# A change to a kernel

A Trainium2 kernel in raw Bass. Each change is traced through the code before it is run; then its result is given, and at the end why.

## The inputs

From the reference program:

~~~python
D_MODEL = 1024
BATCH = 1
SEQ = 512
DEPTH = 1
CHUNK = 64
N_META = 16
Q_BLOCK = 128
N_PAD = Q_BLOCK - N_META
PREFIX = N_PAD + N_META
MIX_WIDTH = D_MODEL
RET_HEADS = 4
RET_DV = (MIX_WIDTH // 2) // RET_HEADS
RET_DK = RET_DV // 2
FOX_HEADS = 8
FOX_DH = (MIX_WIDTH // 2) // FOX_HEADS
D_FF = 2816
CONV_W = 3
ROPE_BASE = 10000.0
EPS = 1e-6
NEG = -1e30
RET_QK = RET_HEADS * RET_DK
RET_V = RET_HEADS * RET_DV
FOX_W = FOX_HEADS * FOX_DH
SPLIT_POINTS = (RET_QK, 2 * RET_QK, 2 * RET_QK + RET_V, 2 * RET_QK + 2 * RET_V,
                2 * RET_QK + 2 * RET_V + FOX_W, 2 * RET_QK + 2 * RET_V + 2 * FOX_W,
                2 * RET_QK + 2 * RET_V + 3 * FOX_W)
IN_WIDTH = 2 * RET_QK + 2 * RET_V + 3 * FOX_W + FOX_HEADS
GRID_W = 64
CTX_LEN = 256
N_HEADS = 16
Q_RANK = 256
KV_RANK = 128
NOPE_DIM = 64
ROPE_DIM = 32
V_DIM = 64
ROPE_THETA = 10000.0
ATTN_SCALE = (NOPE_DIM + ROPE_DIM) ** -0.5
CONV_CH = D_MODEL
CONV_WIDTH = 31
CONV_HALF = CONV_WIDTH // 2
def setup_inputs(seed=0):
    out = dict(first_inputs(seed))
    for name, value in second_inputs(seed + 1).items():
        if name != "x":
            out[name + "_2"] = value
    return out
def setup_inputs(seed=0):
    import zlib
    import numpy as np
    out = dict(_drawn_inputs(seed))
    spreads = {}
    factors = {'ret_norm_g': 3.005,
     'conv_b': 2.776,
     'ctx_2': 3.897,
     'norm1_g_2': 6.185,
     'q_norm_g_2': 8.0,
     'kv_norm_g_2': 8.0,
     'conv_b_2': 42.561,
     'conv_ln_g_2': 27.794,
     'conv_ln_b_2': 51.421,
     'final_g_2': 8.187,
     'norm2_g_2': 4.949}
    for name, (base, spread) in spreads.items():
        noise = np.random.default_rng([zlib.crc32(name.encode()), seed]).standard_normal(out[name].shape)
        drawn = base * np.exp(spread * noise) if base else spread * noise
        out[name] = __import__('jax').numpy.asarray(drawn.astype(out[name].dtype))
    for name, factor in factors.items():
        out[name] = (out[name] * factor).astype(out[name].dtype)
    return out
~~~

## The kernel

This version passes the check below. Parts that the changes do not touch are left out, as marked.

~~~python
from collections import deque, namedtuple
from contextlib import ExitStack
from itertools import chain as chained
import numpy as np
import concourse.bass as bass
from concourse import mybir
from concourse.alu_op_type import AluOpType as ALU
ACT = mybir.ActivationFunctionType
F32 = mybir.dt.float32
BF16 = mybir.dt.bfloat16
U32 = mybir.dt.uint32
AX_X = mybir.AxisListType.X
# ... lines 13 to 16 left out
NT = SEQ // P
# ... lines 18 to 37 left out
PH, TOPK, NKEY = 8, 16, 128
# ... lines 39 to 72 left out
        self.before, self.free = before, (out, before + reads)
# ... lines 74 to 103 left out
class Ring:
    def __init__(self, n):
        self.order, self.at, self.loads, self.before, self.turns = list(range(n)), 0, [0] * n, [None] * n, []
    def turn(self, load=True):
        b = self.order[self.at % len(self.order)]
# ... lines 109 to 111 left out
        self.before[b] = len(self.turns) - 1
        return self.before[b]
def halves(ap):
    return ap.rearrange("p (a n) -> p a n", a=2)
def tiles():
    return [(NT, META, 0)] + [(j, P, META + j * P) for j in range(NT)]
def flat(ap):
    return ap.rearrange("p h k -> p (h k)")
class Kernel:
    def weight(self, unit):
        return self.wring[self.ring.turns[unit][0]]
    def arrived(self, unit):
        b, loads, before = self.ring.turns[unit]
        return self.sem.ld_weights[b], 16 * loads
    def up_blocks(self, unit):
        w = self.weight(unit)[:].rearrange("p (k h v m) -> p k h v m", k=KC, h=2, v=2)
        low, high = slice(0, KC // 2), slice(KC // 2, KC)
        return w[:, low, :, 0, :], w[:, high, :, 0, :], w[:, low, :, 1, :], w[:, high, :, 1, :]
    def up_sum(self, u_, x):
        return self.up_sums[u_ % 2][:, x, :, :].rearrange("p k (h m) -> p k h m", h=2)
    def pw_sum(self, u_, x):
        return self.pw_sums[u_][:, x, :, :].rearrange("p k (h m) -> p k h m", h=2)
    def pw_windows(self):
        return [self.padded[:, c:c + KC // 2, a:a + SEQ // 2] for c in (0, KC // 2) for a in (0, SEQ // 2)]
    def up_windows(self):
        at = META - LEAD
        return [self.xnT2[:, c:c + KC // 2, a:a + NAH] for c in (0, KC // 2) for a in (at, at + NAH)]
    def mod_rows_of(self, turn):
        return MOD_ORDER[turn], sum(2 if m < 4 else 1 for m in MOD_ORDER[:turn])
    def picks(self, b):
        return self.order[b][2] * TOPK
    def pick_rows(self, j):
        return slice(j % 2 * PAIR, (j % 2 + 1) * PAIR)
    def picks_before(self, b):
        return sum(self.picks(n) for n in range(b))
    def groups_before(self, b):
        return sum(len(self.groups(n)) for n in range(b))
    def groups(self, b):
        n = self.picks(b)
        pairs = [(j, 2) for j in range(0, n, 2)]
# ... lines 152 to 157 stand in the diff
        return [rs[n:n + 4] for n in range(0, len(rs), 4)]
    def query_key(self, r, tile):
        return ("pq", 0, r, tile) if tile < 2 and r < 4 else ("pq", tile // 2, r)
    def finishes(self, b):
        return b > 0 and self.order[b - 1][1] + self.order[b - 1][2] == PH
    def route_begins(self, b):
        return 3 if self.finishes(b) else 0
    def beside(self, b, finish_tile, route):
        ends = finish_tile(self.order[b - 1][0]) if self.finishes(b) else ()
        rest = (self.route_begins(b) + 1) * self.steps(b) - (3 if self.finishes(b) else 0)
        return chained(ends, range(rest), route(b + 1) if b + 1 < len(self.order) else ())
    def beside_dense(self, dense, sparse, steps):
        for piece, n in zip(dense, steps):
            piece()
            for _ in range(n):
                next(sparse)
    def nothing(self):
        pass
    def turned_parts(self, u, i):
        if i == NT:
            return u.pair[:, 0, :], None
        if i == NT - 1:
            return u.pair[:, 0, :], u.pair[0:META, 1, 0:P]
        return u.pair[:, 0, P:], u.pair[0:META, 0, 0:P]
    def gap(self, n):
        return range(n)
    def lagging(self, steps):
        return chained(range(2), steps)
    def q(self, r, tile):
        return self.q_group(0, r)[:, tile % 2 * P:(tile % 2 + 1) * P]
    def q_group(self, g, r):
        return self.qT[r // 8][:, (r % 8) * 2 * P:(r % 8 + 1) * 2 * P]
def memory(k):
    nc = k.nc
    base = -(-nc.sbuf_base // 64) * 64
    def at(name, word, shape, dt=F32):
        return nc.alloc_sbuf_tensor_at(name, shape, dt, offset=base + 4 * word)
    k.ident = at("ident", 0, [P, P])
    k.ident16 = at("ident16", 128, [P, P], BF16)
    k.ones = at("ones", 192, [P, P])
# ... lines 198 to 226 left out
    k.rope1 = [at(f"rope1_{i}", word, [P, 2, NK]) for i, word in enumerate((48304, 49360, 18216, 19272))]
# ... lines 228 to 233 left out
    k.up_sums = [at(f"up_sums{i}", word, [P, 3, KC // 2, 2 * P]) for i, word in enumerate((42024, 29480))]
    k.up_xsums = [at(f"up_xsums{i}", word, [P, KC // 2, NAH]) for i, word in enumerate((32552, 45096, 46128))]
# ... lines 236 to 262 left out
    k.pw_sums = [at(f"pw_sums{i}", word, [P, 3, KC // 2, 2 * P]) for i, word in enumerate((38952, 42024))]
    k.pw_xsums = [at(f"pw_xsums{i}", word, [P, KC // 2, SEQ // 2]) for i, word in enumerate((46120, 47144, 28200))]
# ... lines 265 to 279 left out
    BH = PH // 2
# ... lines 281 to 283 left out
    k.cand, k.rest = (t[:].rearrange("p (h n) -> p h n", h=BH) for t in (scores, left))
    k.subkeys = at("subkeys", 25384, [P, 2 * PH, NKEY])
# ... lines 286 to 317 left out
def tensor_program(k):
# ... lines 319 to 325 left out
    def chain(out, pairs, start=True, stop=True):
        for n, (lhsT, rhs) in enumerate(pairs):
# ... lines 328 to 369 left out
    def first_stage():
        pe.wait_ge(s.ld_ident, 16)
        k.ring.order = [0, 1]
# ... lines 373 to 433 left out
    def retention():
# ... lines 435 to 450 left out
        def values(h):
            sT = k.scoresT[h % 2]
            u = take(("ret_v", h), n=2, among=(2, 3))
            for x, j in enumerate(RET_ORDER):
# ... lines 455 to 556 left out
    def mixer():
        k.ring.order, k.ring.at = [2], 0
        k.lent1 = k.ring.turn(load=False)
        k.ring.order, k.ring.at = [0, 1], 0
        attention1 = retention()
        k.beside_dense(gates1() + forgetting_rows(0, (0, 1)), attention1, BESIDE_RET)
        for _ in attention1:
            pass
        attention1 = fox()
        k.beside_dense(forgetting_values() + forgetting_rows(1, (0,)) + first_out(), attention1, BESIDE_FOX)
        for _ in attention1:
            pass
# ... lines 569 to 581 left out
    def second_out():
# ... lines 583 to 595 left out
        k.ring.order, k.ring.at = [2, 0, 1], 0
# ... lines 597 to 605 left out
    def ffn_up():
# ... lines 607 to 620 left out
        k.ring.order, k.ring.at = [2, 0, 1] + (NF // 2 - 3) // 2 * [2, 1, 0, 1] + [2, 1, 1], 0
# ... lines 622 to 626 left out
        k.ring.order, k.ring.at = [0, 1, 2], 0
# ... lines 628 to 666 left out
    def ffn_down():
        splits = [(0, 8), (8, 16), (16, NF)]
        for half in range(2):
# ... lines 670 to 672 left out
            for n, (f0, f1) in enumerate(splits):
# ... lines 674 to 892 left out
    def merge(g, tiles_):
        cut, part = slice(tiles_[0], tiles_[-1] + 1), KC // len(tiles_)
        for u_ in range(2):
            unit, w = weights(KC, 512)
            for v in range(4):
                n = 4 * u_ + v
                u = take(("o", g, n))
                for c in range(KC):
# ... lines 901 to 903 left out
                    last = pe.matmul(u.pair[:, 0, 0:len(tiles_) * P], w[:, c, v * P:(v + 1) * P], k.heads[:, cut, c, :], start=c == 0, stop=c == KC - 1)
# ... lines 905 to 917 left out
    def out2(g, tiles_):
        for half in range(2):
# ... lines 920 to 922 left out
            for i in tiles_:
                yield from out2_piece(half, i, w)
            k.ring_done[unit] = ps.of["out2", half, tiles_[-1]].full[-1]
    def queries2(g, tiles_, first=0):
        part = KC // len(tiles_)
        for u_ in range(first, 4):
            unit, w = weights(KC, 512)
            for v in range(4):
                u = take(("pq", g, 4 * u_ + v))
                for c in range(KC):
                    last = pe.matmul(u.pair[:, 0, 0:len(tiles_) * P], w[:, c, v * P:(v + 1) * P], k.merged[:, c, tiles_[0] * P:(tiles_[-1] + 1) * P],
                                     start=c == 0, stop=c == KC - 1)
                    if c == KC - 1:
                        last.then_inc(u.fill())
                        k.ring_done[unit] = u.full[-1]
                    if c % part == part - 1:
                        yield
    def transposed2(i):
        pe.wait_ge(s.h2, i + 1)
        turn(("h2T", i), k.h2[:, i, :])
    def dense(g):
        tiles_ = k.late[g]
        yield from merge(g, tiles_)
        yield from k.gap(2)
        yield from out2(g, tiles_)
        yield from k.gap(4)
        for i in tiles_:
            transposed2(i)
            yield
        yield from k.gap(2)
        for i in tiles_:
            pe.wait_ge(*ps.of["h2T", i].free)
        yield from queries2(g, tiles_)
    def mod_row(i):
        u = take(("row", i), n=2)
        pe.wait_ge(s.spread, i + 1)
        for a in range(2):
            last = pe.matmul(u.pair[:, a, :], k.ones[:], k.spare_row[:, a * 512:(a + 1) * 512], start=True, stop=True)
        last.then_inc(u.fill())
    def first_tiles():
        tiles_ = k.late[0]
        for n, _ in enumerate(merge(0, tiles_)):
            if n in (3, 7, 11):
                mod_row(n // 4)
        k.ring.order, k.ring.at = [0, 1, 2], 0
        (unit_a, wa), (unit_b, wb) = weights(KC, 512), weights(KC, 512)
        pe.wait_ge(s.merged, KC)
        def whole(piece):
            for _ in piece:
                pass
        whole(out2_piece(0, 0, wa))
        whole(out2_piece(1, 0, wb))
        whole(out2_piece(0, 1, wa))
        mod_row(3)
        transposed2(0)
        whole(out2_piece(1, 1, wb))
        k.ring_done[unit_a], k.ring_done[unit_b] = ps.of["out2", 0, 1].full[-1], ps.of["out2", 1, 1].full[-1]
        unit, w = weights(KC, 512)
        k.ring.order, k.ring.at = [0, 1], 0
        def first_queries(i, r):
            u = take(("pq", 0, r, i))
            chain(u.pair[:, 0, 0:P], [(w[:, c, r * P:(r + 1) * P], k.merged[:, c, i * P:(i + 1) * P]) for c in range(KC)]).then_inc(u.fill())
            k.ring_done[unit] = u.full[-1]
        pe.wait_ge(*ps.of["h2T", 0].free)
        first_queries(0, 0)
        first_queries(0, 1)
        route(0)
        first_queries(0, 2)
        first_queries(0, 3)
        transposed2(1)
# ... lines 993 to 1002 stand in the diff
            pe.wait_ge(s.ld_sub, 16)
        for u_, rs in enumerate(k.parts(b)):
            u = take(("route", b, u_))
            for n, r in enumerate(rs):
                pe.wait_ge(*ps.of[k.query_key(r, i)].free)
                last = pe.matmul(u.pair[:, 0, n * P:(n + 1) * P], k.q(r, i), k.subkeys[:, r, :], start=True, stop=True)
            last.then_inc(u.fill())
    def peer(rest):
        late = chained(rest, dense(1))
        pick = 0
        for b, (i, h0, nh) in enumerate(k.order):
            last_batch = h0 + nh == PH
            if h0 == 0:
                acc = take(("peer", i), n=2)
                ps.held.add(acc.at)
            for g, (j0, size) in enumerate(k.groups(b)):
                for half in range(2):
                    for x in range(size):
                        slot, loads, before = k.gathers[pick + x]
                        if half == 0:
                            pe.wait_ge(s.diag, pick + x + 1)
                            pe.wait_ge(s.ld_slot[slot], 16 * loads)
                        last = pe.matmul(acc.pair[k.pick_rows(j0 + x), half, :], k.diags[(pick + x) % DIAGS],
                                         k.slots[slot][:, D + half * 512:D + (half + 1) * 512],
                                         start=h0 == 0 and j0 + x < 2, stop=last_batch and j0 + x >= nh * TOPK - 2)
                        if half:
                            last.then_inc(s.picked)
                        elif pick + x == len(k.gathers) - 1:
                            last.then_inc(s.half_picked)
# ... lines 1032 to 1038 stand in the diff
    rotated()
    mixer()
    second_out()
    ffn_up()
    ffn_down()
    conv_in()
    latents_and_norm()
    conv_out()
    attention()
    peer(first_tiles())
def scalar_program(k):
    act, s, of = k.nc.scalar, k.sem, k.psum.of
    A, stat, v, root = k.A, k.stat, Tally(k.sem.act_step), Tally(k.sem.root)
    def load(dst, name, sem):
        act.dma_start(dst, A[name]).then_inc(sem, 16)
    def rstd(key, src, n, j, scratch):
        act.activation(scratch[0:n, :], src, ACT.Square, accum_out=stat[0:n, 0, j:j + 1]).then_inc(v.up())
        act.wait_ge(*v.now())
        act.activation(stat[0:n, 1, j:j + 1], stat[0:n, 0, j:j + 1], ACT.Sqrt, bias=k.eps[0:n, :], scale=1.0 / D).then_inc(root.up())
        k.rooted[key] = root.now()
    def turn(key, dst, scale, shift=None):
        u = of[key]
        act.wait_ge(*u.full[1])
        for c in range(4, KC):
            ins = act.activation(dst[:, c, :], u.pair[:, 1, (c - 4) * P:(c - 3) * P], ACT.Identity, scale=scale[c],
                                 bias=shift[c] if shift else 0.0)
        ins.then_inc(u.out)
    def copy_out(key, dst, src, func=ACT.Copy, **more):
        u = of[key]
        act.wait_ge(*u.full[-1])
        act.activation(dst, src, func, **more).then_inc(u.out)
    def loads():
        load(k.ident[:], "ident", s.ld_ident)
        load(k.cols[:], "cols", s.ld_const)
    def first_stage():
        gain = [col(k, "attn_g", c) for c in range(KC)]
        act.wait_ge(s.ones, 2)
        act.activation(stat[:, 1, 5:6], k.eps[:, :], ACT.Sqrt)
        for i in range(NT + 3):
            if i < NT:
                act.wait_ge(s.ld_x[i], 16)
# ... lines 1080 to 1196 left out
    def mixer():
        attention1 = retention()
        k.beside_dense([lambda j=j: gate1(j) for j in range(RH)] + [lambda x=x: forgetting_row(0, x) for x in range(4)], attention1, BESIDE_RET)
        for _ in attention1:
            pass
# ... lines 1202 to 1204 left out
        for _ in attention1:
            pass
# ... lines 1207 to 1284 left out
    def feature_norm(key, views, n, rank, first, root):
        for x, view in enumerate(views):
# ... lines 1287 to 1360 left out
    def transposed2(i):
        turn(("h2T", i), k.merged[:, :, i * P:(i + 1) * P], [k.ones[:, 0:1]] * KC)
    def stack(i):
# ... lines 1364 to 1366 left out
        late = k.h2_late[i % 2]
        act.activation(late[0:PAIR, :], k.h2[PAIR:P, i, :], ACT.Copy).then_inc(v.up())
        act.activation(late[PAIR:P, :], k.h2[PAIR:P, i, :], ACT.Copy).then_inc(v.up())
        act.wait_ge(*v.now())
        act.activation(k.h2[PAIR:P, i, :], k.h2[0:PAIR, i, :], ACT.Copy).then_inc(s.stacked)
    def queries2(g, first=0):
        n = len(k.late[g])
        for r in range(first, 2 * PH):
            yield from k.gap(n - 1)
            copy_out(("pq", g, r), k.q_group(g, r), of["pq", g, r].pair[:, 0, 0:n * P])
            yield
    def dense(g):
        tiles_ = k.late[g]
        yield from k.gap(KC * len(tiles_) + 2)
        yield from k.gap(KC * len(tiles_))
        for n in range(4):
            if n < len(tiles_):
                norm4(tiles_[n])
            yield
        for i in tiles_:
            transposed2(i)
            yield
        yield from k.gap(2)
        yield from queries2(g)
    def first_tiles():
        act.wait_ge(*of["a_v", AH // 2 - 1, 1].full[-1])
        load(k.final[:], "norm2_g", s.ld_norm2)
        load(k.subkeys[:], "sub_keys", s.ld_sub)
        load(k.count16[:], "count16", s.ld_count)
        for i in range(3):
            mod_row(i)
        act.wait_ge(s.gain2, 1)
        load(k.final[:], "final_g", s.ld_final2)
        norm4(0)
        mod_row(3)
        transposed2(0)
        norm4(1)
        def first_queries(i, r):
            copy_out(("pq", 0, r, i), k.q(r, i), of["pq", 0, r, i].pair[:, 0, 0:P])
        first_queries(0, 0)
        first_queries(0, 1)
        routing = route(0)
        next(routing)
        first_queries(0, 2)
# ... lines 1411 to 1425 stand in the diff
            act.wait_ge(s.gated, b)
        for u_, rs in enumerate(k.parts(b)):
            n = len(rs)
            copy_out(("route", b, u_), k.scores[:, 4 * u_:4 * u_ + n, :].rearrange("p r k -> p (r k)"), of["route", b, u_].pair[:, 0, 0:n * P])
        for _ in range(12):
            yield
        g = flat(k.gate_exp[:, 0:nh, :])
        act.wait_ge(s.gate_logits, b + 1)
        act.activation(g, g, ACT.Exp).then_inc(s.gate_exp)
        yield
    def finish_last():
        i = NT - 1
        act.activation(stat[:, 1, 7:8], k.eps[:, :], ACT.Sqrt)
        for half in range(2):
            cut = slice(half * 512, (half + 1) * 512)
            act.wait_ge(s.x5, i + 1 + half)
            act.activation(k.last_scratch[:, cut], k.x[:, i, cut], ACT.Square, accum_out=stat[:, 0, 6 + half:7 + half]).then_inc(v.up())
            act.wait_ge(*v.now())
            if half == 0:
                act.activation(stat[:, 1, 6:7], stat[:, 0, 6:7], ACT.Identity, bias=k.eps[:, :], scale=1.0 / D).then_inc(v.up())
                act.wait_ge(*v.now())
        act.activation(stat[:, 1, i:i + 1], stat[:, 0, 7:8], ACT.Sqrt, bias=stat[:, 1, 6:7], scale=1.0 / D).then_inc(root.up())
        k.rooted["last", i] = root.now()
    def finish_tile(i):
        yield
        yield
        act.wait_ge(s.x5, i + 1)
        rstd(("last", i), k.x[:, i, :], P, i, k.h2[:, i, :])
        if i + 2 < NT:
            stack(i + 2)
        yield
    def first_tile():
        rows()
        seen = 0
        for _ in dense(0):
            seen += 1
            if seen == k.dense_steps(0) - 24:
                routing = route(0)
                next(routing)
        for _ in routing:
# ... lines 1466 to 1472 stand in the diff
            cf, hid = k.coef[b % 2], k.hidden[b % 2]
            for j0, size in k.groups(b):
                group += 1
                act.wait_ge(s.hidden, group)
                act.activation(cf[:, j0:j0 + size], hid[:, j0:j0 + size], ACT.Gelu).then_inc(s.gelu)
                act.wait_ge(s.coef, group)
                for j in range(j0, j0 + size):
                    if pick >= DIAGS:
                        act.wait_ge(s.picked, pick - DIAGS + 1)
                    act.activation(k.diags[pick % DIAGS], k.ident2[:], ACT.Copy, scale=cf[:, j:j + 1]).then_inc(s.diag)
# ... lines 1483 to 1489 stand in the diff
    loads()
    first_stage()
    rotated()
    mixer()
    ffn_up()
    ffn_down()
    conv_in()
    latents_and_norm()
    conv_out()
    attention()
    peer(first_tiles())
def vector_program(k):
    dve, s, of = k.nc.vector, k.sem, k.psum.of
    stat, v = k.stat, Tally(k.sem.dve_step)
    def inverse(n, j, key):
        dve.wait_ge(*k.rooted[key])
        dve.reciprocal(stat[0:n, 2, j:j + 1], stat[0:n, 1, j:j + 1]).then_inc(v.up())
        dve.wait_ge(*v.now())
        return stat[0:n, 2, j:j + 1]
    def turn(key, dst, scale, shift=None):
        u = of[key]
        dve.wait_ge(*u.full[0])
        for c in range(4):
            part = u.pair[:, 0, c * P:(c + 1) * P]
            if shift:
                ins = dve.tensor_scalar(dst[:, c, :], part, scale[c], shift[c], ALU.mult, ALU.add)
            else:
                ins = dve.tensor_scalar(dst[:, c, :], part, scale[c], None, ALU.mult)
        ins.then_inc(u.out)
    def turn_meta(key, dst, gain):
        u = of[key]
        dve.wait_ge(*u.full[-1])
        dve.tensor_tensor(dst[:, :, 0:META], u.pair[:, 0, 0:KC * META].rearrange("p (c m) -> p c m", c=KC),
                          gain.unsqueeze(2).to_broadcast([P, KC, META]), ALU.mult).then_inc(u.out)
    def norm1():
        gain = [col(k, "attn_g", c) for c in range(KC)]
        for i in range(NT + 1):
            if i < NT:
                r = inverse(P, i, ("norm1", i))
                dve.tensor_scalar(k.xn1[:, i, :], k.x[:, i, :], r, None, ALU.mult).then_inc(s.xn1)
# ... lines 1530 to 1570 left out
    def retention():
        def masks(h):
            sT = k.scoresT[h % 2]
            for x, j in enumerate(RET_ORDER):
# ... lines 1575 to 1643 left out
        n, cut, u = P if i < NT else META, slice(half * 512, (half + 1) * 512), of["out", part, half, i]
# ... lines 1645 to 1649 left out
    def mixer():
# ... lines 1651 to 1654 left out
        for _ in attention1:
            pass
# ... lines 1657 to 1685 left out
    def ffn_up():
# ... lines 1687 to 1708 left out
        cut = NAH - LEAD
# ... lines 1710 to 1742 left out
        def some(steps, n):
            for _ in range(n):
                next(steps, None)
# ... lines 1746 to 1780 left out
        for _ in mods:
            pass
        for _ in mod_sums(NF // 2):
            pass
# ... lines 1785 to 1863 left out
    def conv_out():
# ... lines 1865 to 1899 left out
        for q in range(4):
            steps = blocks(q)
            next(steps)
            if q == 2:
                feature_norm("n_cq", [k.cq[:, 0, :], k.cq[:, 1, :]], SEQ, [col(k, "q_g", 0), col(k, "q_g", 1)], k.feature_root[0])
            next(steps)
            if q == 2:
                feature_norm("n_ckv", [k.ckv[:, 0:SEQ]], SEQ, [col(k, "kv_g")], k.feature_root[1])
            next(steps)
# ... lines 1909 to 1961 left out
    def merge(g, tiles_, n):
        u, cut = of["o", g, n], slice(tiles_[0] * P, (tiles_[-1] + 1) * P)
        dve.wait_ge(*u.full[-1])
        dve.tensor_tensor(k.sig_a[:, g, n, :], u.pair[:, 0, 0:len(tiles_) * P], k.sig_a[:, g, n, :], ALU.mult).then_inc(u.out)
# ... lines 1966 to 1968 left out
        u, cut = of["out2", half, i], slice(half * 512, (half + 1) * 512)
# ... lines 1970 to 1978 left out
    def dense(g):
        tiles_ = k.late[g]
        for n in range(KC):
            yield from k.gap(len(tiles_) - 1)
            merge(g, tiles_, n)
            yield
        yield from k.gap(2)
        for half in range(2):
            for i in tiles_:
                yield from k.gap(3)
                add_out2(half, i)
                yield
        for n in range(4):
            if 0 < n <= len(tiles_):
                norm4(tiles_[n - 1])
            yield
        for i in tiles_:
            transposed2(i)
            yield
        yield from k.gap(2 + 2 * PH * len(tiles_))
    def mod_row(i):
        if i:
            dve.wait_ge(*of["row", i - 1].full[-1])
        dve.tensor_tensor(k.spare_row[:].rearrange("p (c n) -> p c n", c=KC), k.ident[:].unsqueeze(1).to_broadcast([P, KC, P]),
                          k.modc[:, 0, (2 + i) * KC:(3 + i) * KC].unsqueeze(2).to_broadcast([P, KC, P]), ALU.mult).then_inc(s.spread)
    def first_tiles():
        tiles_ = k.late[0]
        mod_row(0)
        for n in range(KC):
            merge(0, tiles_, n)
            if n in (1, 3, 5):
                mod_row(n // 2 + 1)
        dve.wait_ge(s.ld_norm2, 16)
        for i in range(3):
            dve.wait_ge(*of["row", i].free)
        dve.scalar_tensor_tensor(k.sc2, k.sc2, 1.0, k.final[:], ALU.add, ALU.mult).then_inc(s.gain2)
        dve.wait_ge(s.gain2, 1)
        add_out2(0, 0)
        add_out2(1, 0)
        norm4(0)
# ... lines 2019 to 2030 stand in the diff
        for r in range(n):
            dve.max(values[:, r, 0:8], row(r)).then_inc(v.up())
        done = v.now()
        yield
        dve.wait_ge(*done)
        for r in range(n):
            dve.max_index(index[:, r, 0:8], values[:, r, 0:8], row(r)).then_inc(v.up())
        yield
        for r in range(n):
            dve.match_replace(left(r), values[:, r, 0:8], row(r), LOW).then_inc(v.up())
        done = v.now()
        yield
        dve.wait_ge(*done)
        for r in range(n):
            dve.max(values[:, r, 8:16], left(r)).then_inc(v.up())
        done = v.now()
        yield
        dve.wait_ge(*done)
        for r in range(n):
            dve.max_index(index[:, r, 8:16], values[:, r, 8:16], left(r)).then_inc(v.up())
        done = v.now()
        yield
        dve.wait_ge(*done)
    def route(b):
        i, h0, nh = k.order[b]
        grid = [P, nh, TOPK, TOPK]
        top, topi, topf = (t[:, 0:2 * nh, :] for t in (k.top, k.topi, k.topf))
        best, besti = k.best[:, 0:nh, :], k.besti[:, 0:nh, :]
        part, partf, picked = (t[:, :, 0:nh, :] for t in (k.part, k.partf, k.picked))
        cand_rows, rest_rows = k.cand[:, 0:nh], k.rest[:, 0:nh]
        cand, rest = (t.rearrange("p h (a b) -> p h a b", a=TOPK) for t in (cand_rows, rest_rows))
        g = k.gate_exp[:, 0:nh, :]
        stacked = [t[b % 2][:, 0:nh * TOPK].rearrange("p (h k a) -> p h k a", h=nh, a=2) for t in (k.expert, k.gate)]
        yield
        for u_ in range(len(k.parts(b))):
            dve.wait_ge(*of["route", b, u_].free)
        yield from top16(2 * nh, lambda r: k.scores[:, r, :], lambda r: k.left[:, r, :], top, topi)
        by_head = top.rearrange("p (h a) k -> p h a k", a=2)
        dve.tensor_tensor(cand, by_head[:, :, 0, :].unsqueeze(3).to_broadcast(grid), by_head[:, :, 1, :].unsqueeze(2).to_broadcast(grid),
                          ALU.add).then_inc(v.up())
        done = v.now()
        yield
        dve.wait_ge(*done)
        yield from top16(nh, lambda r: cand_rows[:, r, :], lambda r: rest_rows[:, r, :], best, besti)
        if b > 1:
            dve.wait_ge(s.picked, k.picks_before(b - 1))
        dve.tensor_tensor(g, best, best[:, :, 0:1].to_broadcast([P, nh, TOPK]), ALU.subtract).then_inc(s.gate_logits)
        dve.tensor_scalar(flat(part[:, 0]), flat(besti), 4, None, ALU.logical_shift_right).then_inc(v.up())
        dve.tensor_scalar(flat(part[:, 1]), flat(besti), 15, None, ALU.bitwise_and).then_inc(v.up())
        dve.wait_ge(*v.now())
        dve.tensor_copy(partf, part).then_inc(v.up())
        dve.tensor_copy(topf, topi).then_inc(v.up())
        done = v.now()
        yield
        dve.wait_ge(*done)
        if b == 0:
            dve.wait_ge(s.ld_count, 16)
        topf_h = topf.rearrange("p (h a) k -> p h a k", a=2)
        for a, hot in enumerate((cand, rest)):
            dve.tensor_tensor(hot, partf[:, a].unsqueeze(3).to_broadcast(grid), k.count16[:].unsqueeze(1).unsqueeze(1).to_broadcast(grid),
                              ALU.is_equal).then_inc(v.up())
            dve.wait_ge(*v.now())
            dve.tensor_tensor(hot, hot, topf_h[:, :, a, :].unsqueeze(2).to_broadcast(grid), ALU.mult).then_inc(v.up())
            done = v.now()
            yield
            dve.wait_ge(*done)
            dve.tensor_reduce(picked[:, a], hot, AX_X, ALU.add).then_inc(v.up())
            dve.wait_ge(*v.now())
            yield
        first, second = (picked[:, a].rearrange("p h (k c) -> p h k c", c=2) for a in range(2))
        for a, src in enumerate((slice(0, PAIR), slice(PAIR, P))):
# ... lines 2102 to 2107 stand in the diff
        dve.reciprocal(k.gsum[:, 1, 0:nh], k.gsum[:, 0, 0:nh]).then_inc(v.up())
        dve.wait_ge(*v.now())
        weight, scale = g.rearrange("p h (k c) -> p h k c", c=2), k.gsum[:, 1, 0:nh].unsqueeze(2)
        for a, src in enumerate((slice(0, PAIR), slice(PAIR, P))):
            for c, dst in enumerate((slice(0, PAIR), slice(PAIR, P))):
                ins = dve.tensor_tensor(stacked[1][dst, :, :, a], weight[src, :, :, c], scale[src].to_broadcast([PAIR, nh, TOPK // 2]), ALU.mult)
        ins.then_inc(s.gated)
    def finish_tile(i):
        y, u = k.h2[:, i, :], of["peer", i]
        dve.wait_ge(s.picked, (i + 1) * PH * TOPK)
        dve.tensor_tensor(halves(y), u.pair, halves(k.g2), ALU.mult).then_inc(u.out)
        yield
        dve.wait_ge(*u.free)
        dve.tensor_tensor(k.x[:, i, :], k.x[:, i, :], y, ALU.add).then_inc(s.x5)
        yield
        r = inverse(P, i, ("last", i))
        yield
        dve.wait_ge(s.ld_final2, 16)
        dve.scalar_tensor_tensor(y, k.x[:, i, :], r, k.final[:], ALU.mult, ALU.mult).then_inc(s.y)
    def finish_last():
        i = NT - 1
        y, u = k.h2[:, i, :], of["peer", i]
        dve.wait_ge(s.ld_final2, 16)
        for half in range(2):
            cut = slice(half * 512, (half + 1) * 512)
            if half == 0:
                dve.wait_ge(s.half_picked, 1)
            else:
                dve.wait_ge(s.picked, NT * PH * TOPK)
            dve.tensor_tensor(y[:, cut], u.pair[:, half, :], k.g2[:, cut], ALU.mult).then_inc(v.up())
            dve.wait_ge(*v.now())
            dve.tensor_tensor(k.x[:, i, cut], k.x[:, i, cut], y[:, cut], ALU.add).then_inc(s.x5)
        dve.wait_ge(s.x5, NT + 1)
        dve.tensor_tensor(y, k.x[:, i, :], k.final[:], ALU.mult).then_inc(v.up())
        r = inverse(P, i, ("last", i))
        dve.tensor_scalar(y, y, r, None, ALU.mult).then_inc(s.y)
    def peer(rest):
        late = k.lagging(chained(rest, dense(1)))
        pick = group = 0
        for b, (i, h0, nh) in enumerate(k.order):
            beside = k.beside(b, finish_tile, route)
            hid, cf, g = k.hidden[b % 2], k.coef[b % 2], k.gate[b % 2]
            rows_of = k.h2[:, i, :], k.h2_late[i % 2][:]
            if h0 == 0:
                dve.wait_ge(s.stacked, i + 1)
            for j0, size in k.groups(b):
                group += 1
                cut = slice(j0, j0 + size)
                for j in range(j0, j0 + size):
                    at, loads, before = k.gathers[pick]
                    slot = k.slots[at]
                    dve.wait_ge(s.ld_slot[at], 16 * loads)
                    ins = dve.tensor_tensor_reduce(slot[:, 0:D], slot[:, 0:D], rows_of[j % 2], 1.0, 0.0, ALU.mult, ALU.add, hid[:, j:j + 1])
                    pick += 1
                ins.then_inc(s.hidden)
                if j0 == 0:
                    dve.wait_ge(s.gated, b + 1)
                dve.wait_ge(s.gelu, group)
# ... lines 2166 to 2172 stand in the diff
    norm1()
    rotated()
    mixer()
    ffn_up()
    ffn_down()
    conv_in()
    layer_norm()
    conv_out()
    attention()
    peer(first_tiles())
def gpsimd_program(k):
    pool, s, of = k.nc.gpsimd, k.sem, k.psum.of
    pool.memset(k.ones[:], 1.0).then_inc(s.ones)
    pool.memset(k.eps[:], EPS).then_inc(s.ones)
    for u_ in range(NF // 2):
        unit = k.up_units[u_]
        low0, high0, low1, high1 = k.up_blocks(unit)
        s1, s2, s4 = (k.up_sum(u_, x) for x in range(3))
        if u_ == 0:
            pool.wait_ge(*of["out", 1, 0, 0].full[-1])
        elif u_ == 1:
            pool.wait_ge(*of["xnT2", NT - 1].full[1])
            pool.wait_ge(s.up_xsum, 4)
        else:
            pool.wait_ge(*k.ring_done[k.up_units[u_ - 2]])
        pool.wait_ge(*k.arrived(unit))
        pool.tensor_tensor(s1, low1, high1, ALU.add).then_inc(s.up_sum)
        pool.wait_ge(s.up_sum, 4 * u_ + 1)
        pool.tensor_tensor(s2, s1, low0, ALU.subtract).then_inc(s.up_sum)
        pool.tensor_tensor(low1, low0, low1, ALU.subtract).then_inc(s.up_sum)
        pool.wait_ge(s.up_sum, 4 * u_ + 2)
        pool.tensor_tensor(s4, high0, s2, ALU.subtract).then_inc(s.up_sum)
    pool.wait_ge(s.gated_up, NF)
    pool.wait_ge(*of["mod", 15].full[-1])
    pool.memset(k.padded[:, :, 0:EDGE], 0.0).then_inc(s.pad)
    pool.memset(k.padded[:, :, EDGE + SEQ:], 0.0).then_inc(s.pad)
    for n in range(1, KC):
        pool.wait_ge(s.conv, n + 1)
        if n > 1:
            pool.wait_ge(s.conv_sum, n - 1)
# ... lines 2213 to 2231 left out
    for b, (i, h0, nh) in enumerate(k.order):
# ... lines 2233 to 2246 left out
def sync_program(k):
# ... lines 2248 to 2250 left out
        buffer, loads, before = k.ring.turns[ring[0]]
# ... lines 2252 to 2282 left out
            weights("w_mod", NF // 2)
    weights("w_in2", 0, KC * 416)
    for unit in range(1, 8):
        weights("w_in2", unit)
    weights("w_in2", 0, KC * 416)
    weights("w_in2", 8)
    for unit in range(2):
        weights("w_pw", unit)
    weights("w_uq", 0, 2 * 1536)
    weights("w_ukv", 0, 2048)
    ring[0] += 1
    for tiles_ in k.late:
        for name, n in (("w_o_mla", 2), ("w_out2", 2), ("w_pq", 4)):
            for unit in range(n):
                weights(name, unit)
    for i in range(NT):
        sp.wait_ge(s.y, i + 1)
        sp.dma_start(k.out[i * P:(i + 1) * P, :], k.h2[:, i, :]).then_inc(s.st_out, 16)
    sp.wait_ge(s.st_out, 16 * NT)
SINGLE = """act_step dve_step ones ld_meta ld_ident ld_const ld_mixer ld_diag ld_ctx ld_final1 ld_rope2 ld_norm2 ld_sub ld_count ld_final2
root xn1 forget run rqk causal16 ret_masked ret_sq ret_mixed fox_nm fox_exp fox_p xn2 mod_sum silu_c up_xsum up_sum conv3 up_silu gated_up gain1 ctxn x3 xn3
down_read pad conv conv_sum centred ln_sq_sum pw_xsum pw_sum pw_gated ln_sq ln_scaled ln_silu kr feature_sq feature kr_copied a_nm a_p q_rope merged spread gain2 x4 h2
gate_logits gate_exp gated expert hidden gelu coef diag picked half_picked x5 y st_out ident2 stacked""".split()
SEVERAL = dict(ld_x=NT, ld_weights=3, ld_rope1=4, ld_slot=12, psum_full=8, psum_out=8)
def program(nc, A, out):
    with ExitStack() as stack:
        def semaphore(name):
            return stack.enter_context(nc.semaphore(name))
        k = Kernel()
        k.nc, k.A, k.out = nc, A, out
        names = {name: semaphore(name) for name in SINGLE}
        names.update({name: [semaphore(f"{name}{i}") for i in range(n)] for name, n in SEVERAL.items()})
        k.sem = namedtuple("Semaphores", list(names))(**names)
        memory(k)
        psum = stack.enter_context(nc.psum_tensor("psum", [P, 8, BANK], F32))
        k.psum = Psum(psum, [Tally(sem) for sem in k.sem.psum_full], k.sem.psum_out)
        k.ring, k.ring_done, k.rooted = Ring(3), {}, {}
        k.late = [[0, 1], [2, 3]]
        k.logits = k.wide + k.turned
        k.fox_items = [(h + a, *tile) for h in range(0, FH, 2) for tile in tiles() for a in range(2)]
# ... lines 2323 to 2329 stand in the diff
        for pick in range(PH * TOPK * NT):
            if pick == 5 * TOPK:
                free.appendleft(7)
            if pick == 3 * PH * TOPK // 2 + TOPK:
                free.extendleft((11, 10, 9, 8))
            slot = free.popleft()
            free.append(slot)
            count[slot] += 1
            k.gathers.append((slot, count[slot], busy.get(slot)))
            busy[slot] = pick
        sums = [(half, i) for i in k.late[0] for half in range(2)] + [(half, i) for half in range(2) for i in k.late[1]]
        k.x4_count = {key: n + 1 for n, key in enumerate(sums)}
        tensor_program(k)
        scalar_program(k)
        vector_program(k)
        gpsimd_program(k)
        sync_program(k)
def constants():
    c = {"ident": np.eye(P, dtype=np.float32)}
    n = np.arange(P)
    pos = (np.arange(NK) + PREFIX - META).astype(np.float64)
    half = RDK // 2
    inv = (1.0 / (np.float32(10000.0) ** (np.arange(half, dtype=np.float32) / np.float32(half)))).astype(np.float32)
    ang = (pos.astype(np.float32)[None, :] * inv[:, None]).astype(np.float32).astype(np.float64)
    cos, sin = np.cos(ang), np.sin(ang)
    log_g = np.log1p(-np.exp2(-5.0 - np.arange(RH)))
    rope1 = np.zeros((4, P, 2, NK))
    mid = pos.mean()
    for j in range(4):
        for s in range(2):
            h = 2 * (j % 2) + s
            decay = np.exp((pos - mid) * log_g[h]) if j < 2 else RDK ** -0.5 * np.exp((mid - pos) * log_g[h])
            for k in range(RDK):
                r = s * RDK + k
                rope1[j, r, 0] = cos[k % half] * decay
                rope1[j, r, 1] = (-sin[k] if k < half else sin[k - half]) * decay
    c["rope1"] = rope1.astype(np.float32)
    swap = np.zeros((P, P), np.float32)
    for b in range(P):
        swap[b + half if b % RDK < half else b - half, b] = 1
# ... lines 2370 to 2392 left out
def units(w, pieces, k=KC):
    w3 = w.reshape(k, P, -1).transpose(1, 0, 2)
    out = np.zeros((len(pieces), P, UNIT), w.dtype)
    for u, ranges in enumerate(pieces):
# ... lines 2397 to 2401 left out
def arrange(i):
# ... lines 2403 to 2446 left out
    a["sub_keys"] = f["sub_keys_2"][0].reshape(2 * PH, NKEY, P).transpose(2, 0, 1)
    a["experts"] = np.concatenate([f["u_experts_2"][0], f["v_experts_2"][0]], axis=1)
    return {k: np.ascontiguousarray(v) for k, v in a.items()}
def kernel(**inputs):
    import concourse.bacc as bacc
    from concourse.bass_utils import run_bass_kernel_spmd
# ... lines 2453 to 2460 left out
~~~

## The check

Each version is built for the chip and then run in the instruction-level simulator with its race detector on. The run must end, and the outputs must be finite and agree with the reference within bounds. A version can fail by a data race, a semaphore race, a deadlock, NaN or inf, wrong values, a read of memory that it has not written, or a refusal by the build. The simulator fills memory that was never written with NaN and refuses most reads of bytes that still belong to an earlier tile.

## Change 1, to the kernel above

~~~diff
--- before.py
+++ after.py
@@ -152,6 +152,8 @@
         return pairs[:-1] + [(n - 2, 1), (n - 1, 1)] if b == len(self.order) - 1 else pairs
     def steps(self, b):
         return 3 if self.picks(b) == TOPK else 2 if self.picks(b) < 3 * TOPK else 1
+    def late_steps(self, b):
+        return 2 if b < 2 else 1
     def parts(self, b):
         h0, nh = self.order[b][1:]
         rs = list(range(2 * h0, 2 * (h0 + nh)))
@@ -993,10 +995,7 @@
         pe.wait_ge(*ps.of["h2T", 1].free)
         for r in range(4):
             first_queries(1, r)
-        rest = queries2(0, tiles_, 1)
-        for _ in range(8):
-            next(rest)
-        return rest
+        return queries2(0, tiles_, 1)
     def route(b):
         i, h0, nh = k.order[b]
         if b == 0:
@@ -1032,7 +1031,8 @@
                 pick += size
                 if g == k.route_begins(b) and b + 1 < len(k.order):
                     route(b + 1)
-                next(late, None)
+                for _ in range(k.late_steps(b)):
+                    next(late, None)
             if last_batch:
                 ps.held.discard(acc.at)
     first_stage()
@@ -1411,15 +1411,15 @@
         first_queries(0, 3)
         stack(0)
         transposed2(1)
+        for _ in routing:
+            pass
         for r in range(4):
             first_queries(1, r)
-        for _ in routing:
-            pass
+        return queries2(0, 4)
+    def later_tiles(rest):
+        yield from rest
         stack(1)
-        rest = queries2(0, 4)
-        for _ in range(8):
-            next(rest)
-        return rest
+        yield from dense(1)
     def route(b):
         i, h0, nh = k.order[b]
         if b:
@@ -1466,7 +1466,7 @@
             pass
     def peer(rest):
         act.wait_ge(s.ident2, 1)
-        late = k.lagging(chained(rest, dense(1)))
+        late = k.lagging(later_tiles(rest))
         pick = group = 0
         for b, (i, h0, nh) in enumerate(k.order):
             beside = k.beside(b, finish_tile, route)
@@ -1483,7 +1483,8 @@
                     pick += 1
                 for _ in range(k.steps(b)):
                     next(beside, None)
-                next(late, None)
+                for _ in range(k.late_steps(b)):
+                    next(late, None)
             for _ in beside:
                 pass
         finish_last()
@@ -2019,12 +2020,15 @@
         add_out2(0, 1)
         transposed2(0)
         add_out2(1, 1)
+        routing = route(0)
+        for _ in range(18):
+            next(routing)
         norm4(1)
+        for _ in routing:
+            pass
         dve.wait_ge(*of["row", 3].free)
-        for n, _ in enumerate(route(0)):
-            if n == 5:
-                transposed2(1)
-        return k.gap(2 * (2 * PH - 4 - 4))
+        transposed2(1)
+        return k.gap(2 * (2 * PH - 4))
     def transposed2(i):
         turn(("h2T", i), k.merged[:, :, i * P:(i + 1) * P], [k.ones[:, 0:1]] * KC)
     def top16(n, row, left, values, index):
@@ -2102,6 +2106,7 @@
             for c, dst in enumerate((slice(0, PAIR), slice(PAIR, P))):
                 ins = dve.scalar_tensor_tensor(stacked[0][dst, :, :, a], first[src, :, :, c], float(NKEY), second[src, :, :, c], ALU.mult, ALU.add)
         ins.then_inc(s.expert)
+        yield
         dve.wait_ge(s.gate_exp, b + 1)
         dve.tensor_reduce(k.gsum[:, 0, 0:nh], g, AX_X, ALU.add).then_inc(v.up())
         dve.wait_ge(*v.now())
@@ -2166,7 +2171,8 @@
                 dve.tensor_tensor(cf[:, cut], cf[:, cut], g[:, cut], ALU.mult).then_inc(s.coef)
                 for _ in range(k.steps(b)):
                     next(beside, None)
-                next(late, None)
+                for _ in range(k.late_steps(b)):
+                    next(late, None)
             for _ in beside:
                 pass
         finish_last()
@@ -2323,7 +2329,7 @@
         k.heads_order = [(h + a, i) for h in range(0, AH, 2) for i in range(NT) for a in range(2)]
         k.feature_sq = [k.sg[1], k.sg[2], k.sg[1], k.sg[0]]
         k.feature_root = [k.sg[0], k.sg[2], k.sg[1]]
-        k.order = [(0, 0, 1), (0, 1, 2), (0, 3, 2), (0, 5, 3)] + [(i, h0, 4) for i in range(1, NT) for h0 in (0, 4)]
+        k.order = [(0, 0, 1), (0, 1, 1), (0, 2, 2), (0, 4, 4)] + [(i, h0, 4) for i in range(1, NT) for h0 in (0, 4)]
         count = [0] * 12
         k.gathers = []
         busy, free = {}, deque((2, 3, 4, 5, 0, 1, 6))
~~~

### Trace

1. Hunks in the diff's order.
 - `late_steps(b)`: 2 for b<2, else 1.
 - PE `first_tiles`: the eight eager steps of `queries2(0, tiles_, 1)` go; the generator is returned untouched.
 - PE `peer`: `late` is stepped `late_steps(b)` times per group.
 - ACT `first_tiles`: the rest of `route(0)` (wait `gate_logits`, Exp) moves before `first_queries(1, r)`. The eight query steps go, and `stack(1)` moves into `later_tiles`, behind the queries.
 - ACT and DVE `peer`: same doubled rate.
 - DVE `first_tiles`: 18 steps of `route(0)`, then `norm4(1)`, the rest of the route, the `row 3` wait, `transposed2(1)`, `gap(24)`.
 - DVE `route`: one more yield after `s.expert`.
 - `k.order`: tile 0 splits into 1, 1, 2 and 4 heads.

2. Shapes. Largest nh is 4 and `BH = PH // 2` is 4, so `cand`, `rest` and `scores` rows (at most 8) fit. `parts(3)` is r=8..15, two units of 4 rows, 512 fp32 each: one bank. Heads 0; 1; 2,3; 4..7 cover all eight. Picks per batch are 16, 16, 32, 64, then 64; groups start at index 0, 8, 16, 32, 64, 96.

3. Are 18 steps of DVE `route` the right place? First yield: 1. `top16`: five yields, 6. After `cand`: 7. Second `top16`: 12. After `topf`: 13, with `gate_logits` incremented in step 13. The two `hot` passes: 17. The new yield after `expert`: 18. So `norm4(1)` falls between `s.expert` and `wait_ge(s.gate_exp, 1)`.

4. Can the start deadlock? ACT does `transposed2(1)` before Exp. It waits for the PE transpose, which waits `s.h2 >= 2` from DVE `norm4(1)`, issued before DVE's gate_exp wait. ACT's own `norm4(1)` stands earlier and needs `add_out2(1, 1)`, issued before the route. `gate_logits` came in step 13. Exp then runs, DVE finishes the route and does its half of h2T; PE waits for both halves before `first_queries(1, r)`. No cycle.

5. The `row 3` wait moved behind the route. Could route(0) overwrite bytes that row 3 still uses, such as `spare_row`? Route's first DVE work waits `of["route", 0, 0].free`. That ACT copy needs the PE route matmul, issued after `mod_row(3)`; PE matmuls complete in program order (as the Trainium skill's TensorE page states). ACT's row 3 copy precedes the route copy on its strict FIFO. The result, presumably `g2`, is read in `finish_tile`, after the kept wait.

6. `s.expert` now fires before `norm4(1)`, so gathers may start earlier. Do slots 2,3,4,5,0,1,6 hold data that `norm4(1)` uses? Its printed surroundings show `x`, `sc2` and `h2`, which `norm4(2)` and `norm4(3)` need much later, while these slots are already in use. ACT's part precedes the route copy. The slot addresses and Pool waits are left out.

7. Queries for early routes. PE does 16 late steps in batch 0, two per r, hence r=4..11. `route(1)` at index 0 needs r=2,3 of tile 0, done in `first_tiles`. `route(2)` at index 8 needs r=4..7. `route(3)` at index 16 needs r=8..15; after 24 steps (index 11) all exist. Every `ps.of` key is taken before use.
 ACT lags two steps: r=4 is copied at index 1, r=11 at index 8, r=15 at step 26 (index 12). `route(2)` therefore waits for copies issued within batch 0, and `route(3)` for copies issued within batches 0 and 1. No ACT wait there needs a later PE group.

8. Step counts across engines: PE 12 units x 2 = 24; ACT 12 copies x 2 = 24; DVE `2 * (16 - 4)` = 24. They agree. `stack(1)` runs on ACT step 27, index 13. DVE needs `stacked >= 2` at index 64; `stack(2)` comes only after index 64, so the count order holds.

9. The serious question: `q_group(self, g, r)` ignores g, so queries of tiles 2,3 overwrite those of tiles 0,1. `route(4)` (tile 1, r=0..7) is issued at index 32. `route(5)` (tile 1, r=8..15) is issued in batch 4 at g=3, since `route_begins(4)` is 3: index 67.
 Dense steps before its queries, from ACT's printed gaps: 18+16+4+2+2 = 42. `pq(1, r)` ends on late step 24+42+2(r+1). For steps above 32 the index is step-17. `pq(1, 0)`: step 68, index 51, after route(4). `pq(1, 8)`: step 84, index 67, the same group as route(5).

10. Inside that group PE runs `if g == k.route_begins(b)...: route(b + 1)` before the late loop. The last matmul of `pq(1, 8)`, carrying the fill increment, follows the route(5) matmuls. ACT's `copy_out` waits for that fill, so its write to r=8 follows all route(5) reads. One group less and tile 1 would read tile 3's queries; as counted, the order holds with no slack.

11. Other end: `route(6)` (tile 2) is issued at index 96; PE's late work ends on step 98, index 81, and ACT/DVE end on step 100, index 83. The old order ended at PE step 90, index 89. Slot 7 joins at pick 80 (group 40): 56 steps by then against 48 before. Slots 8..11 join at pick 208 (group 104), after all dense work. The hidden Pool waits of these slots meet no later event than before.

12. Double buffers. `route(b)` waits `picked >= picks_before(b - 1)` for b>1: route(2) waits 16, route(3) waits 32. Both belong to batches whose diag and coef work stands earlier on ACT and DVE. ACT's copy into `scores` waits `gated >= b`, still the last act of a route. Beside steps: batches 0 and 1 offer 24, need 3+19; batch 2 offers 32, needs 2+19; batch 3 offers 32, needs 1+19. ACT's Exp stays at route step 13, DVE's wait is at step 19, so the added yield only loosens it.

13. PSUM: `peer` takes two held banks before the pending query units. At index g PE fills r=4+g, and ACT frees r=3+g in the same group. Few banks are outstanding, and the route units are copied in the next group. `take` is left out, but no circular wait follows from the printed order. Weight turns keep their sequence.

14. Weighing: the riskiest change is the faster late stream against the shared `qT`, closed by `route(b + 1)` standing before the late loop at index 67. Next are the earlier `expert` and the moved `row 3` wait, the latter ordered through the route copy. No fault was found; what remains rests on hidden Pool waits and `take`. The version is expected to pass.

Verdict before the run: it passes the check (chance of passing: 82 in 100).

### Result

The version passed the check. It also gave the right result on a Trainium2 chip.

## Why change 1 passed

A near version deadlocked:

~~~text
DeadlockException: Deadlock detected!
simulate(): machine quiescent with 24 timeline(s) still parked — deadlock:
  core 0 I-13807: parked on SemWait { wait: SyncWait { sync_type: semaphore, id: 212, ant_name: Some("psum_out3"), wait_mode: sem_ge_imm, wait_value: Some(53), wait_reg: None }, receive_overhead_ns: 7 }
  core 0 I-16393: parked on SemWait { wait: SyncWait { sync_type: semaphore, id: 171, ant_name: Some("picked"), wait_mode: sem_ge_imm, wait_value: Some(35), wait_reg: None }, receive_overhead_ns: 8 }
[cut]
~~~

From that version to this one:

~~~diff
--- before.py
+++ after.py
@@ -154,5 +154,5 @@
         return 3 if self.picks(b) == TOPK else 2 if self.picks(b) < 3 * TOPK else 1
     def late_steps(self, b):
-        return 2 if b < 1 else 1
+        return 2 if b < 2 else 1
     def parts(self, b):
         h0, nh = self.order[b][1:]
~~~

The tight place is `route(3)`. PE issues it in group index 16, and it waits for the ACT copies of r=8..15. ACT takes two lag steps and then two steps per copy, so r=15 is copied on ACT's late step 26.

ACT runs its `beside` steps before its late steps. Batch 2 gives two `beside` steps per group, and the first two are idle. Its `route(3)` therefore starts in index 17, where the first `next` issues the copies that wait for PE's route fills.

With `return 2 if b < 2 else 1`, step 26 falls in index 12, well before that wait. With `b < 1`, 24 steps are done at the end of index 15, and step 26 falls in index 17, behind the route copy on the same queue. ACT then waits for PE's route(3) fill, PE waits for the r=15 copy, and that copy stands behind ACT's wait.

The message fits. Likely the `psum_out3` wait at 53 is DVE waiting for ACT's copy of the second unit of `route(3)`. Index 16 ends with 34 picks, so the wait `picked` >= 35 can never be met; its owner is not printed. The deciding rule comes from the code: a copy must be issued before any wait on the same engine that depends on it. The Trainium skill's strict FIFO for ScalarE gives the no-overtaking part.

The trace in hindsight. The forecast was right. Step 7 decided it: r=15 copied "at step 26 (index 12)" recounts correctly, and "No ACT wait there needs a later PE group" holds. It did not set index 12 beside index 17, where ACT's own route(3) copy waits, so the actual margin was left unstated; step 14 ranked a stream that runs too fast above one that runs too slow. Step 10 is false where it says "One group less and tile 1 would read tile 3's queries" and "no slack": ACT's own route(5) copy, which waits for PE's route(5) fills, is issued in index 68 before that group's late steps, while the copy of `pq(1, 8)` is late step 86 in index 69. One group earlier it would still stand behind the route copy. Step 6 rested on unprinted slot addresses and Pool waits, step 11 on hidden Pool waits, step 13 on the unprinted `take`. The passing run raised none of these doubts in the simulator, and the chip run gave the right result.

To carry over. When a change retimes interleaved generators on an in-order engine, find the group in which the producer's last step is issued and the group in which that same engine first waits on its consumer. Check the order inside a shared group too.
